# A change to a kernel

A Trainium2 kernel in raw Bass for eight cores. Each change is traced through the code before it is run; then its result is given, and at the end why.

## The inputs

From the reference program:

~~~python
D_MODEL = 2048
BATCH = 4
SEQ = 2048
DEPTH = 2
DEC_BATCH = 128
DEC_SEQ = 1
PAST_LEN = 16384
PAGE_SIZE = 128
HEAD_DIM = 128
POOL_WIDTH = D_MODEL // 4
POOL_WINDOWS = (2, 4, 8, 16)
POOL_GW = POOL_WIDTH // len(POOL_WINDOWS)
POOL_BUF = max(POOL_WINDOWS) - 1
CONV_WIDTH = (D_MODEL - POOL_WIDTH) // 2
CONF_K = 31
SC_WIDTH = D_MODEL - POOL_WIDTH - CONV_WIDTH
SC_K = 3
FFN_K = 3
D_FF = ((8 * D_MODEL // 3 + 255) // 256) * 256
PLE_DIM = 256
IN_COLS = POOL_WIDTH + 2 * CONV_WIDTH + 3 * SC_WIDTH
EPS = 1e-6
kernel_name = "hybrid_pool_conformer_shortconv_decoder_step"
def setup_inputs(seed: int = 0) -> dict:
    key = jax.random.key(seed)
    ks = jax.random.split(key, 32)
    f = jnp.float32
    nrm = lambda k, shape, s: jax.random.normal(k, shape, f) * s
    return {
        "x_prompt": nrm(ks[0], (BATCH, SEQ, D_MODEL), 1.0),
        "x_sample": nrm(ks[1], (DEC_BATCH, DEC_SEQ, D_MODEL), 1.0),
        "p_prompt": nrm(ks[2], (DEPTH, BATCH, SEQ, PLE_DIM), 1.0),
        "p_sample": nrm(ks[3], (DEPTH, DEC_BATCH, DEC_SEQ, PLE_DIM), 1.0),
        "state_pool": nrm(ks[4], (DEPTH, DEC_BATCH, POOL_BUF, POOL_WIDTH), 1.0),
        "state_conf": nrm(ks[5], (DEPTH, DEC_BATCH, CONF_K - 1, CONV_WIDTH), 0.5),
        "state_sc": nrm(ks[6], (DEPTH, DEC_BATCH, SC_K - 1, SC_WIDTH), 0.5),
        "state_ffn": nrm(ks[7], (DEPTH, DEC_BATCH, FFN_K - 1, 2 * D_FF), 1.0),
        "norm_mix": 1.0 + nrm(ks[8], (DEPTH, D_MODEL), 0.02),
        "w_in": nrm(ks[9], (DEPTH, D_MODEL, IN_COLS), D_MODEL ** -0.5),
        "w_pool": nrm(ks[10], (DEPTH, len(POOL_WINDOWS), POOL_GW, POOL_GW), POOL_GW ** -0.5),
        "pool_scale": 1.0 + nrm(ks[11], (DEPTH, POOL_WIDTH), 0.02),
        "conf_dw": nrm(ks[12], (DEPTH, CONF_K, CONV_WIDTH), CONF_K ** -0.5),
        "conf_dw_b": nrm(ks[13], (DEPTH, CONV_WIDTH), 0.02),
        "conf_ln_g": 1.0 + nrm(ks[14], (DEPTH, CONV_WIDTH), 0.02),
        "conf_ln_b": nrm(ks[15], (DEPTH, CONV_WIDTH), 0.02),
        "conf_pw": nrm(ks[16], (DEPTH, CONV_WIDTH, CONV_WIDTH), CONV_WIDTH ** -0.5),
        "conf_pw_b": nrm(ks[17], (DEPTH, CONV_WIDTH), 0.02),
        "sc_conv": nrm(ks[18], (DEPTH, SC_K, SC_WIDTH), SC_K ** -0.5),
        "w_out": nrm(ks[19], (DEPTH, D_MODEL, D_MODEL), D_MODEL ** -0.5),
        "norm_ffn": 1.0 + nrm(ks[20], (DEPTH, D_MODEL), 0.02),
        "w_up": nrm(ks[21], (DEPTH, D_MODEL, 2 * D_FF), D_MODEL ** -0.5),
        "ffn_conv": nrm(ks[22], (DEPTH, FFN_K, 2 * D_FF), FFN_K ** -0.5),
        "w_down": nrm(ks[23], (DEPTH, D_FF, D_MODEL), D_FF ** -0.5),
        "norm_ple": 1.0 + nrm(ks[24], (DEPTH, D_MODEL), 0.02),
        "ple_gate": nrm(ks[25], (DEPTH, D_MODEL, D_MODEL), D_MODEL ** -0.5),
        "ple_proj": nrm(ks[26], (DEPTH, PLE_DIM, D_MODEL), PLE_DIM ** -0.5),
        "norm_final": 1.0 + nrm(ks[27], (D_MODEL,), 0.02),
    }
~~~

## The kernel

This version passes the check below. Parts that the changes do not touch are left out, as marked.

~~~python
import numpy as np
from contextlib import ExitStack
from dataclasses import dataclass
import concourse.bass as bass
import concourse.mybir as mybir
from concourse.bass_utils import run_bass_kernel_spmd
F32 = mybir.dt.float32
BF16 = mybir.dt.bfloat16
AF = mybir.ActivationFunctionType
ALU = mybir.AluOpType
AX = mybir.AxisListType
L = 2
# ... lines 13 to 16 left out
NS = 16
TOK = 1024
HALO = 64
PE_ = HALO + TOK
W = PE_ + NS
# ... lines 22 to 26 left out
CUTS = (0, CUT1, CUT2, W)
WB = 376
# ... lines 29 to 32 left out
JO = (3, 4, 5, 0, 1, 2)
# ... lines 34 to 40 left out
TA_O = TB_O + 2 * WB
GB_O = TA_O + 2 * WB
D4_O = GB_O + W
# ... lines 44 to 47 left out
LNR_O = GB_O + W // 2
# ... lines 49 to 52 left out
HIN_O = ACC_O + 6 * (WB - 12)
# ... lines 54 to 70 left out
    def up(self, *event, by=1):
        self.n += by
        assert event not in self.seen, (self.name, event)
        self.seen[event] = self.n
        return self.handle, by
    def note(self, *event):
        self.seen[event] = self.n
    def at(self, *event):
        return self, self.known[event] if self.known is not None else 1
# ... lines 80 to 82 left out
    def wait_ge(self, signal, value):
        if self.passed.get(signal.name, 0) < value:
            self.e.wait_ge(signal.handle, value)
            self.passed[signal.name] = value
class Banks:
# ... lines 88 to 90 left out
    def take(self, key):
# ... lines 92 to 94 left out
        old, self.held[i] = self.held[i], key
        return i, old
# ... lines 97 to 105 left out
class Squares:
# ... lines 107 to 113 left out
    def sq(self, U, m, b, n):
        o = self.o + self.index[m, b] % self.nsq * (WB // 2)
        return U[:, o:o + WB // 2].bitcast(BF16)[:, 0:n]
# ... lines 117 to 119 left out
    def acc(self, U, b, n):
        o = self.o + self.nsq * WB // 2 + b * WB
        return U[:, o:o + n]
    def half(self, U, i, b, n):
        o = self.o + self.nsq * WB // 2 + 3 * WB + (2 * b + i) * (WB // 2)
        return U[:, o:o + WB // 2].bitcast(BF16)[:, 0:n]
# ... lines 126 to 143 left out
TILES = weight_tiles()
# ... lines 145 to 148 left out
SEMS = ["filled", "a_sq", "a_rstd", "a_gate", "a_row", "a_conv", "a_ln", "a_cat", "a_sc", "a_tap", "a_fin", "a_warm",
        "v_set", "v_row", "v_bank", "v_gate", "v_diag", "v_conv", "v_ln", "v_cat", "v_sc", "v_pool", "v_res", "v_hist", "v_tap", "v_act",
        "v_emb", "v_norm", "g_sum",
        "s_gain", "s_cst", "s_hist", "s_hp0", "s_hp1", "s_hs", "s_hf", "s_fo0", "s_fo1", "s_ns", "s_old", "s_wpl", "s_ptb", "s_ptw", "s_y0", "s_y1"]
SEMS += [f"s_rep{i}" for i in range(4)] + [f"s_hx{i}" for i in range(12)] + [f"s_w{i}" for i in range(NWB)]
def build_program(known):
# ... lines 155 to 157 left out
    xT = dt_in("xT", [128, KC * W])
    pT = dt_in("pT", [L, 128, 2, W])
# ... lines 160 to 172 left out
    yT = dt_out("yT", [128, KC * W])
# ... lines 174 to 179 left out
    with ExitStack() as es:
        sb = lambda n, shp, dt=F32: es.enter_context(nc.sbuf_tensor(n, shp, dt))
        h_t = sb("h", [128, KC * W])
        xa_t = sb("xa", [128, KC, W], BF16)
        xb_t = sb("xb", [128, KC, W], BF16)
        wb_t = sb("wb", [128, NWB, 2048], BF16)
        cst_t = sb("cstt", [128, NCST])
        rstd_t = sb("rstd", [128, W])
        ones_t = sb("ones", [128, 128], BF16)
# ... lines 189 to 191 left out
        U_t = sb("U", [128, NU])
        ps_t = es.enter_context(nc.psum_tensor("ps", [128, 8, 512], F32))
        signals = {n: Signal(n, es.enter_context(nc.semaphore(n)), known.seen[n] if known else None) for n in SEMS}
        (filled, a_sq, a_rstd, a_gate, a_row, a_conv, a_ln, a_cat, a_sc, a_tap, a_fin, a_warm,
         v_set, v_row, v_bank, v_gate, v_diag, v_conv, v_ln, v_cat, v_sc, v_pool, v_res, v_hist, v_tap, v_act,
         v_emb, v_norm, g_sum,
# ... lines 198 to 205 left out
        def span(s, b):
            return ((s, CUT1), (CUT1, CUT2), (CUT2, W))[b]
# ... lines 208 to 211 left out
        def cb(l, b):
            return span(32 * l + 30, b)
        def fb(l, b):
            return span(32 * l + 32, b)
        def cs(name, i0, n=1):
            return cst_t[:, COFF[name] + i0:COFF[name] + i0 + n]
        def Uf(o, n):
            return U_t[:, o:o + n]
        def Ub(o, n):
            return U_t[:, o:o + (n + 1) // 2].bitcast(BF16)[:, 0:n]
        def hv(t, k, n, lo, hi):
            b = 0 if lo < CUT1 else 1 if lo < CUT2 else 2
            c, w = CUTS[b], CUTS[b + 1] - CUTS[b]
            return t[:, KC * c + k * w:KC * c + (k + n) * w].rearrange("p (k w) -> p k w", k=n)[:, :, lo - c:hi - c]
        def h1(k, lo, hi):
            return hv(h_t, k, 1, lo, hi)[:, 0, :]
        def bank_of(key):
            return ps_t[:, banks.of(key), :]
        sq0 = lambda k, n: Ub(k * (WB // 2), n)
        tb = lambda i, n: Uf(TB_O + i * WB, n)
        ta = lambda i, n: Uf(TA_O + i * WB, n)
        Gb = lambda i: Ub(GB_O + i * (W // 2), W)
        sil_v = Ub(0, 6 * W).rearrange("p (j w) -> p j w", j=6)
        d4_v = Ub(D4_O, 1024)
# ... lines 236 to 241 stand in the diff
        psm = lambda i: Uf(i * (W - 30), W - 30)
        u_v = Uf(2 * (W - 30), W)
        pt_v = Uf(LNR_O, 16)
        ph_v = lambda i: Uf(LNR_O + 16 + i * 240, 240)
        acc_v = lambda i, a, n: Uf(ACC_O + (2 * i + a) * (WB - 12), n)
        acc2 = lambda i: Uf(ACC_O + 2 * i * (WB - 12), 2 * (WB - 12)).rearrange("p (a w) -> p a w", a=2)
        hin_v = Uf(HIN_O, 512)
        hcon = lambda i: Uf(HIN_O + 512 + i * 256, 256)
        fst = lambda i: Uf(HIN_O + 1024 + i * 288, 288)
        ptw_v = Ub(0, 2 * D).rearrange("p (k m) -> p k m", k=2)
        ptb_v = Ub(D, 2 * W).rearrange("p (k w) -> p k w", k=2)
        gs = lambda i, n: Uf(GS_O + i * (WB - 12), n)
        pg = lambda i, n: Uf(GS_O + (2 + i) * (WB - 12), n)
        rep = lambda l, i: CT[l][:, 12 * i:12 * i + 4, :]
        def conv_v(l):
            return CT[l][:, 4:16, :].rearrange("p k w -> p (k w)").bitcast(F32).rearrange("p (j w) -> p j w", j=6)
        def catv(l, k, lo, hi):
            if PHYS[k] is None:
                return Ub(SC0_O, W - 30)[:, lo - 32 * l - 30:hi - 32 * l - 30]
            return CT[l][:, PHYS[k], lo:hi]
        def row(l, what, k, b):
            if what == "x" and l or what == "p" and (k + b) % 2 == 0:
                return a_row.at(l, what, k, b)
            return v_row.at(l, what, k, b)
# ... lines 266 to 275 left out
        sums = lambda l, what: {"n": sums_n, "p": sums_p, "e": sums_x if l == 0 else sums_y}[what]
# ... lines 277 to 291 left out
        def conv_at(l, j, b):
            at = {(2, 2): 0, (3, 0): 1, (3, 2): 2} if l == 0 else {(1, 2): 0, (2, 2): 1, (3, 2): 2}
            return at.get((j, b), j - 1 if j > 3 and b == 2 else None)
# ... lines 295 to 298 left out
        def _(e):
            p = Lane(e)
            number = iter(range(len(TILES)))
            def weights(i):
                _, _, nt, _, nk = TILES[i]
                p.wait_ge(*s_w[i % NWB].at(i))
                return wb_t[:, i % NWB, 0:nt * nk * 128].rearrange("p (t k m) -> p t k m", t=nt, k=nk)
            def bank(key):
                i, old = banks.take(key)
                if old is not None:
                    p.wait_ge(*banks.free(old, signals))
                return ps_t[:, i, :]
            def chain(out, ks, lhs, rhs, first=True, key=None):
                for k in ks:
                    ins = e.matmul(out, lhsT=lhs(k), rhs=rhs(k), start=first and k == ks[0], stop=key is not None and k == ks[-1])
                if key is not None:
                    ins.then_inc(*filled.up(*key))
            def product(l, what, key, i, lo, hi, b, o=0, fresh=False):
                out, w = bank(key)[:, o:o + hi - lo], weights(i)
                step = 2 if fresh else KC
                for k in range(0, KC, step):
                    if fresh:
                        p.wait_ge(*row(l, what, k, b))
                        p.wait_ge(*row(l, what, k + 1, b))
                    chain(out, range(k, k + step), lambda c: w[:, 0, c, :], lambda c: XT[l][:, c, lo:hi],
                          k == 0, key if k + step == KC else None)
            def ones(l, what, b, s, o, hi_lo, part=None):
                n = hi_lo
                key = (l, "ss", what, b)
                direct = list(range(KC - s.nd, KC))
                out = (bank(key) if part != 1 else bank_of(key))[:, 0:n]
                if part != 1:
                    if s.split:
                        for i in range(2):
                            p.wait_ge(*g_sum.at(l, what, "half", i, b))
                            e.matmul(out, lhsT=ones_t[:], rhs=s.half(U_t, i, b, n), start=i == 0, stop=False)
                    else:
                        p.wait_ge(*g_sum.at(l, what, "acc", KC - s.nd - 1, b))
                        e.matmul(out, lhsT=onesf_t[:], rhs=s.acc(U_t, b, n), start=True, stop=False)
                todo = direct if part is None else direct[:-2] if part == 0 else direct[-2:]
                for m in todo:
                    p.wait_ge(*a_sq.at(l, what, m, b))
                    ins = e.matmul(out, lhsT=ones_t[:], rhs=s.sq(U_t, m, b, n), start=False, stop=m == KC - 1)
# ... lines 342 to 345 left out
            def first_pairs():
                ws = [next(number) for _ in range(4)]
                names = [("gb", 0), ("ga", 0), ("gb", 1), ("ga", 1)]
                def part(b, out, i, q):
# ... lines 350 to 352 left out
                    chain(out[:, 0:hi - lo], range(4 * q, 4 * q + 4), lambda k: w[:, 0, k, :], lambda k: xa_t[:, k, lo:hi], q == 0,
# ... lines 354 to 356 left out
                def squares(b, out, q):
# ... lines 358 to 360 left out
                    chain(out[:, 0:hi - lo], range(4 * q, 4 * q + 4), lambda k: ones_t[:], lambda k: sq0(k, hi - lo), q == 0, (0, "ss", "x", b) if q == 3 else None)
# ... lines 362 to 391 left out
            def conv(l, j):
                d = d4_v.rearrange("p (r c m) -> p r c m", r=8, c=4)
                rv = rep(l, ALT[j])
                for b in range(3):
                    lo, hi = cb(l, b)
                    hp = min(hi, PE_)
                    key = (l, "conv", j, b)
                    out = bank(key)
                    p.wait_ge(*v_diag.at(l, j))
                    for half in copied(l, j):
                        p.wait_ge(*half.at(l, j))
                    for r in range(8):
                        for c in range(4):
                            ins = e.matmul(out[32 * c:32 * c + 32, 0:hp - lo], lhsT=d[:, r, c, :], rhs=rv[:, c, lo - 4 * r:hp - 4 * r], start=r == 0, stop=r == 7)
                    ins.then_inc(*filled.up(*key))
            def pair(l, j):
                ws = [next(number) for _ in range(2)]
                for b in range(3):
                    lo, hi = zb(l, b)
                    for i, name in enumerate(("gb", "ga")):
                        product(l, "x", (l, name, j, b), ws[i], lo, hi, b, fresh=l == 1 and j == 0 and i == 0)
                        if b == 2:
                            filled.note("w", ws[i])
                        if l and (j, b, i) == (0, 1, 0):
                            ones(0, "e", 2, sums_x, 0, width(*fb(0, 2)))
                    if conv_at(l, j, b) is not None:
                        conv(l, conv_at(l, j, b))
            def triple(l, j, mids=None):
                ws = [next(number) for _ in range(3)]
                for b in range(3):
                    lo, hi = cb(l, b)
                    for i, (name, o) in enumerate((("sh", 2), ("sv", 2), ("sg", 0))):
                        product(l, "x", (l, name, j, b), ws[i], lo - o, hi, b)
                        if b == 2:
                            filled.note("w", ws[i])
                    if mids:
                        mids(b)
            def channels(l, what, b):
# ... lines 430 to 437 stand in the diff
                        channels(l, "var", c)
            def pointwise(l):
                for mp in range(3):
                    i = next(number)
                    for t in range(2):
                        for b in range(3):
                            lo, hi = cb(l, b)
                            key = (l, "pw", 2 * mp + t, b)
                            out, w = bank(key), weights(i)
                            p.wait_ge(*a_ln.at(l, "silu", 2, b))
                            chain(out[:, 0:hi - lo], range(6), lambda k: w[:, t, k, :], lambda k: sil_v[:, k, lo:hi], True, key)
                    filled.note("w", i)
            def pool_in(l, g):
                i = next(number)
                for b in range(3):
                    lo, hi = ub(l, b)
                    product(l, "x", (l, "u", g, b), i, lo, hi, b)
                filled.note("w", i)
            def pool_out(l, g):
                for b in range(3):
                    lo, hi = cb(l, b)
# ... lines 459 to 461 left out
                    p.wait_ge(*v_pool.at(l, "sample", g))
                    chain(out[:, 0:hi - lo], range(1), lambda k: wpl_v[:, g, :], lambda k: CT[l][:, PHYS[g], lo:hi], True, key)
# ... lines 464 to 469 left out
            def mix_out(l):
                order = list(range(4, KC)) + list(range(4))
                def one(i, m, b):
                    lo, hi = cb(l, b)
                    key = (l, "out", m, b)
                    out, w = bank(key)[:, 0:hi - lo], weights(i)
                    for n, k in enumerate(order):
# ... lines 477 to 489 left out
                for b in range(3):
                    for t in range(WTAIL):
                        one(ws[t], KC - WTAIL + t, b)
                        if b and t == 2:
                            ones(l, "n", b - 1, sums_n, 0, width(*cb(l, b - 1)))
            def up(l, q, js):
                ws = {j: [next(number) for _ in range(2)] for j in js}
                for b in range(3):
                    lo, hi = fb(l, b)
                    for j in js:
                        for a in range(2):
                            o = 2 if b and q else 0
                            product(l, "n", (l, "up", j, a, b), ws[j][a], lo if o else lo - 2, hi, b, o, fresh=not q and j == 0 and a == 0)
                            if b == 2:
                                filled.note("w", ws[j][a])
                            if (j, a, b) == (1, 0, 0):
                                ones(l, "n", 2, sums_n, 0, width(*cb(l, 2)))
            def down(l, q):
                for mp in range(KC // 2):
                    i = next(number)
                    for t in range(2):
                        for b in range(3):
# ... lines 512 to 515 left out
                            chain(out[:, 0:hi - lo], range(FGS[q]), lambda k: w[:, t, k, :], lambda k: CT[l][:, (FST[q] + k) % 16, lo:hi], True, key)
                    filled.note("w", i)
            def ffn(l):
                for q in range(len(FGS)):
# ... lines 520 to 523 left out
                    for n, j in enumerate(js):
# ... lines 525 to 529 left out
            def embed(l):
                s = sums(l, "e")
                def step(i, m, b):
# ... lines 533 to 538 left out
                    chain(out[:, 0:hi - lo], range(2), lambda k: ptw_v[:, k, m * 128:(m + 1) * 128], lambda k: ptb_v[:, k, lo:hi], True, key)
# ... lines 540 to 549 left out
                for n, b in enumerate(bs):
# ... lines 551 to 559 left out
            for l in range(L):
# ... lines 561 to 565 left out
                conv(l, 5)
                triple(l, 1, lambda b: channels(l, "mean", b))
# ... lines 568 to 583 left out
        def _(e):
# ... lines 585 to 592 left out
            def root(l, what, b, lo, hi):
                key = (l, "ss", what, b)
                a.wait_ge(*filled.at(*key))
                e.activation(out=rstd_t[:, lo:hi], in_=bank_of(key)[:, 0:hi - lo], func=AF.Ln, scale=1.0 / D, bias=EPS).then_inc(*a_rstd.up(l, what, "log", b))
                banks.freed(key, a_rstd)
                a.wait_ge(*a_rstd.at(l, what, "log", b))
                e.activation(out=rstd_t[:, lo:hi], in_=rstd_t[:, lo:hi], func=AF.Exp, scale=-0.5).then_inc(*a_rstd.up(l, what, b))
# ... lines 600 to 604 left out
            def send(l, j):
                g, rv, z = Gb(j % 2), rep(l, ALT[j]), 32 * l
                a.wait_ge(*v_gate.at(l, j, 2))
                if conv_before(j) is not None:
                    a.wait_ge(*filled.at(l, "conv", conv_before(j), 2))
# ... lines 610 to 613 left out
            def conv(l, j):
                for b in range(3):
                    lo, hi = cb(l, b)
                    hp = min(hi, PE_)
                    key = (l, "conv", j, b)
                    a.wait_ge(*filled.at(*key))
                    a.wait_ge(*s_cst.at())
                    e.activation(out=conv_v(l)[:, j, lo:hp], in_=bank_of(key)[:, 0:hp - lo], func=AF.Identity, bias=cs("cdb", l * 6 + j)).then_inc(*a_conv.up(l, j, b))
                    banks.freed(key, a_conv)
            def pair(l, j):
                for b in range(3):
                    if l and (j, b) == (0, 1):
                        root(0, "e", 2, *fb(0, 2))
                    if conv_at(l, j, b) is not None:
                        conv(l, conv_at(l, j, b))
                    sigmoid(l, j, b)
                send(l, j)
            def triple(l, j, mids=None):
                for b in range(3):
                    lo, hi = cb(l, b)
                    n = hi - lo
                    a.wait_ge(*v_sc.at(l, "v", j, b))
                    if triple_before(j, b):
                        a.wait_ge(*v_cat.at(l, "sc", *triple_before(j, b)))
                    e.activation(out=sct_c(b % 2)[:, 0:n], in_=sct_v(b % 2)[:, 2:2 + n], func=AF.Identity, scale=cs("scw", (l * 6 + j) * 3 + 2)).then_inc(*a_sc.up(l, j, b))
                    if mids:
# ... lines 640 to 645 stand in the diff
            def normed(l, b):
                if b == 0:
                    for c in range(3):
                        lo, hi = cb(l, c)
                        key = (l, "var", c)
                        a.wait_ge(*filled.at(*key))
                        e.activation(out=lnr_v(lo, hi), in_=bank_of(key)[:, 0:hi - lo], func=AF.Ln, scale=1.0 / 768, bias=EPS).then_inc(*a_ln.up(l, "log", c))
                        banks.freed(key, a_ln)
                        a.wait_ge(*a_ln.at(l, "log", c))
                        e.activation(out=lnr_v(lo, hi), in_=lnr_v(lo, hi), func=AF.Exp, scale=-0.5).then_inc(*a_ln.up(l, "rstd", c))
                lo, hi = cb(l, b)
                for j in JO:
                    a.wait_ge(*v_ln.at(l, "out", j, b))
                    e.activation(out=sil_v[:, j, lo:hi], in_=conv_v(l)[:, j, lo:hi], func=AF.Silu, scale=cs("lng", l * 6 + j), bias=cs("lnb", l * 6 + j)).then_inc(*a_ln.up(l, "silu", j, b))
            def pointwise(l):
                a.wait_ge(*a_ln.at(l, "silu", JO[-1], 2))
                for m in range(6):
                    for b in range(3):
                        lo, hi = cb(l, b)
                        key = (l, "pw", m, b)
                        a.wait_ge(*filled.at(*key))
                        e.activation(out=catv(l, 4 + m, lo, hi), in_=bank_of(key)[:, 0:hi - lo], func=AF.Identity, bias=cs("pwb", l * 6 + m)).then_inc(*a_cat.up(l, "pw", m, b))
                        banks.freed(key, a_cat)
            def pool_out(l, g):
                for b in range(3):
                    lo, hi = cb(l, b)
# ... lines 672 to 675 left out
            def square(l, what, m, b, lo, hi):
                s, n = sums(l, what), hi - lo
                if m == 0:
                    e.activation(out=s.acc(U_t, b, n), in_=h1(m, lo, hi), func=AF.Square).then_inc(*a_sq.up(l, what, m, b))
                    return
                if s.before(m, b):
                    om, ob = s.before(m, b)
                    if om < KC - s.nd:
                        a.wait_ge(*g_sum.at(l, what, "acc", om, ob))
                    else:
                        a.wait_ge(*filled.at(l, "ss", what, ob))
                e.activation(out=s.sq(U_t, m, b, n), in_=h1(m, lo, hi), func=AF.Square).then_inc(*a_sq.up(l, what, m, b))
            def mix_out(l):
                for m, b in OUT_ORDER:
                    if b and m == KC - WTAIL + 2:
                        root(l, "n", b - 1, *cb(l, b - 1))
                    a.wait_ge(*v_res.at(l, "out", m, b))
                    square(l, "n", m, b, *cb(l, b))
# ... lines 694 to 708 left out
            def silu(l, j, b, i3):
                lo, hi = fb(l, b)
                a.wait_ge(*(v_tap.at(l, j, "sample") if b == 2 else v_tap.at(l, j, 0, b)))
                e.activation(out=acc_v(i3, 0, hi - lo), in_=acc_v(i3, 0, hi - lo), func=AF.Silu).then_inc(*a_gate.up(l, "ffn", j, b))
            def ffn(l):
                behind = None
                for q in range(len(FGS)):
                    for js, b in up_steps(q):
                        for j in js:
                            if (q, j, b) == (0, 1, 0):
                                root(l, "n", 2, *cb(l, 2))
# ... lines 720 to 727 left out
            def embed(l):
# ... lines 729 to 739 left out
                for n, (m, b) in enumerate(order):
# ... lines 741 to 749 left out
                    if last and n == len(order) - 1:
                        a.wait_ge(*v_set.at("ones"))
                        e.activation(out=scr_t[:], in_=ones_t[:, 0:1], func=AF.Ln).then_inc(*a_warm.up())
# ... lines 753 to 755 left out
                if last:
                    root(l, "e", LAST[2], *fb(l, LAST[2]))
                    for i, (k, nk) in enumerate(END_ROWS):
# ... lines 759 to 762 left out
            for l in range(L):
# ... lines 764 to 782 left out
                conv(l, 5)
# ... lines 784 to 796 left out
        def _(e):
# ... lines 798 to 817 left out
                    banks.freed(key, v_bank)
            def mix(l, j, b):
                lo, hi = zb(l, b)
                n, i = hi - lo, (b + j) % 2
                v.wait_ge(*a_gate.at(l, j, b))
                v.wait_ge(*v_bank.at(l, "ga", j, b))
                if j > 1:
                    for half in copied(l, j - 2):
                        v.wait_ge(*half.at(l, j - 2))
                e.tensor_tensor(out=Gb(j % 2)[:, lo:hi], in0=ta(i, n), in1=tb(i, n), op=ALU.mult).then_inc(*v_gate.up(l, j, b))
                gated[i] = (l, j, b)
                if b == 2:
                    if l:
                        v.wait_ge(*s_ns.at(0))
                    o = PE_ - 30 - lo
                    e.tensor_tensor(out=ns_t[:, OFF_C + 46 * j:OFF_C + 46 * j + 46], in0=ta(i, n)[:, o:o + 46], in1=tb(i, n)[:, o:o + 46], op=ALU.mult).then_inc(*v_gate.up(l, j, "state"))
                    gated[i] = (l, j, "state")
            def diagonals(l, j):
                wide = cs("cd4", (l * 6 + j) * 32, 32).unsqueeze(2).broadcast_to([128, 32, 32])
                unit = cs("id4", 0, 32).unsqueeze(1).broadcast_to([128, 32, 32])
                v.wait_ge(*s_cst.at())
# ... lines 839 to 851 stand in the diff
                v.wait_ge(*s_hist.at(l, j))
                e.tensor_tensor(out=p3, in0=p3, in1=cs("cdh", o, 30).unsqueeze(1).broadcast_to([128, 16, 30]), op=ALU.mult).then_inc(*v_conv.up(l, "taps", j))
                v.wait_ge(*v_conv.at(l, "taps", j))
                e.tensor_reduce(out=r1_v, in_=p3, axis=AX.X, op=ALU.add).then_inc(*v_conv.up(l, "sum", j))
                v.wait_ge(*v_conv.at(l, "sum", j))
                v.wait_ge(*v_gate.at(l, j, "state"))
                e.scalar_tensor_tensor(out=r1_v, in0=ns_t[:, OFF_C + 46 * j + 30:OFF_C + 46 * j + 46], scalar=cs("cdh", o + 30), in1=r1_v,
                                       op0=ALU.mult, op1=ALU.add).then_inc(*v_conv.up(l, "now", j))
                v.wait_ge(*v_conv.at(l, "now", j))
                e.tensor_scalar(out=conv_v(l)[:, j, PE_:W], in0=r1_v, scalar1=cs("cdb", l * 6 + j), scalar2=None, op0=ALU.add).then_inc(*v_conv.up(l, "sample", j))
                v.wait_ge(*v_conv.at(l, "sample", j))
# ... lines 863 to 869 stand in the diff
                        diagonals(l, diag_at(l, j, b))
            def short_state(l):
                s4 = shs_v.rearrange("p (j k b) -> p j k b", j=6, k=2)
                v.wait_ge(*s_hs.at(l))
                e.tensor_tensor(out=s4, in0=s4, in1=cs("scw", l * 18, 18).rearrange("p (j k) -> p j k", j=6)[:, :, 0:2].unsqueeze(3).broadcast_to([128, 6, 2, 16]),
                                op=ALU.mult).then_inc(*v_hist.up(l, "short", 0))
                v.wait_ge(*v_hist.at(l, "short", 0))
                e.tensor_tensor(out=s4[:, :, 0, :], in0=s4[:, :, 0, :], in1=s4[:, :, 1, :], op=ALU.add).then_inc(*v_hist.up(l, "short", 1))
            def triple(l, j, mids=None):
                o = (l * 6 + j) * 3
                s4 = shs_v.rearrange("p (j k b) -> p j k b", j=6, k=2)
                for b in range(3):
                    lo, hi = cb(l, b)
                    n = hi - lo
                    npr = min(hi, PE_) - lo
                    V, cv = sct_v(b % 2), sct_c(b % 2)
                    key = (l, "sh", j, b)
                    v.wait_ge(*filled.at(*key))
                    v.wait_ge(*rstd_x(l, b))
                    v.wait_ge(*(v_cat.at(l, "sc", *((j, b - 1) if b else (j - 1, 2))) if b or j else v_gate.at(l, 5, "state")))
                    e.tensor_tensor(out=sct_h[:, 0:n + 2], in0=bank_of(key)[:, 0:n + 2], in1=rstd_t[:, lo - 2:hi], op=ALU.mult).then_inc(*v_bank.up(*key))
# ... lines 891 to 903 left out
                    for k in (1, 0):
                        if k == 0:
                            v.wait_ge(*v_sc.at(l, "tap", j, b, 1))
                        e.scalar_tensor_tensor(out=cv[:, 0:npr], in0=V[:, k:k + npr], scalar=cs("scw", o + k), in1=cv[:, 0:npr], op0=ALU.mult, op1=ALU.add).then_inc(*v_sc.up(l, "tap", j, b, k))
                    if b == 2:
                        e.tensor_copy(out=ns_t[:, OFF_S + 18 * j:OFF_S + 18 * j + 18], in_=V[:, npr:npr + 18]).then_inc(*v_sc.up(l, "state", j))
                        v.wait_ge(*v_hist.at(l, "short", 1))
                        e.tensor_tensor(out=cv[:, npr:n], in0=cv[:, npr:n], in1=s4[:, j, 0, :], op=ALU.add).then_inc(*v_sc.up(l, "sample", j))
                        v.wait_ge(*v_sc.at(l, "sample", j))
# ... lines 913 to 916 left out
            def centred(l, b):
                lo, hi = cb(l, b)
                key = (l, "mean", b)
                v.wait_ge(*filled.at(*key))
                for j in JO:
                    e.scalar_tensor_tensor(out=conv_v(l)[:, j, lo:hi], in0=bank_of(key)[:, 0:hi - lo], scalar=-1.0 / 768, in1=conv_v(l)[:, j, lo:hi],
                                           op0=ALU.mult, op1=ALU.add).then_inc(*v_ln.up(l, "mean", j, b))
                banks.freed(key, v_ln)
            def normed(l, b):
                lo, hi = cb(l, b)
                v.wait_ge(*a_ln.at(l, "rstd", 2))
                for j in JO:
                    v.wait_ge(*a_ln.at(l, "sq", j, b))
                    e.tensor_tensor(out=conv_v(l)[:, j, lo:hi], in0=conv_v(l)[:, j, lo:hi], in1=lnr_v(lo, hi), op=ALU.mult).then_inc(*v_ln.up(l, "out", j, b))
            def pointwise(l):
                for m in range(6):
                    lo = cb(l, 0)[0]
                    v.wait_ge(*a_cat.at(l, "pw", m, 0))
                    e.tensor_tensor(out=catv(l, 4 + m, lo, HALO), in0=catv(l, 4 + m, lo, HALO), in1=cs("mask", lo, HALO - lo), op=ALU.mult).then_inc(*v_cat.up(l, "mask", m))
            def pool_in(l, g):
                for b in range(3):
# ... lines 938 to 940 left out
                    if g < 3:
                        v.wait_ge(*v_pool.at(l, "sample", g + 1))
                    e.tensor_tensor(out=u_v[:, lo:hi], in0=bank_of(key)[:, 0:hi - lo], in1=rstd_t[:, lo:hi], op=ALU.mult).then_inc(*v_bank.up(*key))
                    banks.freed(key, v_bank)
            def pool_sums(l, g):
                w, z, c0 = POOLW[g], 32 * l, 32 * l + 30
                v.wait_ge(*v_bank.at(l, "u", g, 2))
                e.tensor_copy(out=ns_t[:, OFF_P + 31 * g:OFF_P + 31 * g + 31], in_=u_v[:, PE_ - 15:W]).then_inc(*v_pool.up(l, "state", g))
                src, so = u_v, 0
                for i in range(g + 1):
# ... lines 951 to 954 left out
                    e.tensor_tensor(out=dst[:, lo - 14:PE_ - 14], in0=src[:, lo - so:PE_ - so], in1=src[:, lo - sh - so:PE_ - sh - so], op=ALU.add).then_inc(*v_pool.up(l, "sum", g, i))
                    src, so = dst, 14
                d, hist = CT[l][:, PHYS[g], c0:W], ph_v(g % 2)
                v.wait_ge(*v_pool.at(l, "sum", g, g))
                e.scalar_tensor_tensor(out=d[:, 0:PE_ - c0], in0=src[:, c0 - so:PE_ - so], scalar=1.0 / w, in1=u_v[:, c0:PE_], op0=ALU.mult, op1=ALU.subtract).then_inc(*v_pool.up(l, "mean", g))
                e.tensor_tensor(out=pt_v, in0=src[:, HALO - so:HALO - so + 16], in1=cs("invc", 16 * g, 16), op=ALU.mult).then_inc(*v_pool.up(l, "few", g))
                v.wait_ge(*v_pool.at(l, "few", g))
                e.tensor_tensor(out=d[:, HALO - c0:HALO - c0 + 16], in0=pt_v, in1=u_v[:, HALO:HALO + 16], op=ALU.subtract).then_inc(*v_pool.up(l, "first", g))
                v.wait_ge(*s_hp[g % 2].at(l, g))
                v.wait_ge(*v_pool.at(l, "first", g))
                e.tensor_reduce(out=pt_v, in_=hist.rearrange("p (s b) -> p s b", b=16)[:, 16 - w:15, :].rearrange("p s b -> p b s"), axis=AX.X, op=ALU.add).then_inc(*v_pool.up(l, "hist", g))
                v.wait_ge(*v_pool.at(l, "hist", g))
                e.tensor_tensor(out=pt_v, in0=pt_v, in1=u_v[:, PE_:W], op=ALU.add).then_inc(*v_pool.up(l, "window", g))
                v.wait_ge(*v_pool.at(l, "window", g))
                e.scalar_tensor_tensor(out=d[:, PE_ - c0:W - c0], in0=pt_v, scalar=1.0 / w, in1=u_v[:, PE_:W], op0=ALU.mult, op1=ALU.subtract).then_inc(*v_pool.up(l, "sample", g))
            def add(l, key, m, b, lo, hi):
                v.wait_ge(*filled.at(*key))
                e.tensor_tensor(out=h1(m, lo, hi), in0=bank_of(key)[:, 0:hi - lo], in1=h1(m, lo, hi), op=ALU.add).then_inc(*v_res.up(*key))
                banks.freed(key, v_res)
            def norm_rows(l, b, ks):
                lo, hi = cb(l, b)
# ... lines 976 to 979 left out
            def mix_out(l):
                for m, b in OUT_ORDER:
                    add(l, (l, "out", m, b), m, b, *cb(l, b))
# ... lines 983 to 985 left out
            def ffn_hist(l, q):
# ... lines 987 to 992 left out
                if q > 1:
                    v.wait_ge(*v_tap.at(l, FST[q - 1] - 1, "sample"))
                e.tensor_tensor(out=hcon(q % 2)[:, 0:32 * nj].rearrange("p (q b) -> p q b", b=16), in0=h5[:, :, 0, :], in1=h5[:, :, 1, :], op=ALU.add).then_inc(*v_hist.up(l, "ffn", q))
            def taps(l, q, j, b, behind):
# ... lines 997 to 1000 left out
                for i in range(2):
# ... lines 1002 to 1012 left out
                    for k in (1, 0):
                        if k == 0:
                            v.wait_ge(*v_tap.at(l, j, i, b, 1))
                        ins = e.scalar_tensor_tensor(out=acc_v(i3, i, npr), in0=out[:, k:k + npr], scalar=cs("ffw", o + 3 * i + k), in1=acc_v(i3, i, npr), op0=ALU.mult, op1=ALU.add)
# ... lines 1017 to 1026 left out
                if b == 2:
# ... lines 1028 to 1030 left out
                    e.tensor_tensor(out=av[:, :, npr:n], in0=av[:, :, npr:n], in1=hcon(q % 2)[:, ho:ho + 32].rearrange("p (a b) -> p a b", a=2), op=ALU.add).then_inc(*v_tap.up(l, j, "sample"))
                return j, b, i3
            def act(l, j, b, i3):
                lo, hi = fb(l, b)
                v.wait_ge(*a_gate.at(l, "ffn", j, b))
                v.wait_ge(*(v_tap.at(l, j, "sample") if b == 2 else v_tap.at(l, j, 1, b)))
                e.tensor_tensor(out=CT[l][:, j % 16, lo:hi], in0=acc_v(i3, 0, hi - lo), in1=acc_v(i3, 1, hi - lo), op=ALU.mult).then_inc(*v_act.up(l, j, b))
            def down(l, q):
                for m, b in DOWN_ORDER:
                    lo, hi = fb(l, b)
                    add(l, (l, "down", q, m, b), m, b, lo, hi)
# ... lines 1042 to 1044 left out
            def ffn(l):
                behind, left = None, list(range(0, KC, 4))
                for q in range(len(FGS)):
                    ffn_hist(l, q)
                    for n, (js, b) in enumerate(up_steps(q)):
# ... lines 1050 to 1066 left out
            def embed(l):
                order = ple_order(l)
                def rest(n):
# ... lines 1070 to 1079 left out
                    e.tensor_tensor(out=h1(m, lo, hi), in0=pg(n % 2, w), in1=h1(m, lo, hi), op=ALU.add).then_inc(*v_emb.up(l, "h", m, b))
                for n, (m, b) in enumerate(order):
# ... lines 1082 to 1099 left out
            e.memset(ones_t[:], 1.0).then_inc(*v_set.up("ones in bfloat16"))
            e.memset(onesf_t[:], 1.0).then_inc(*v_set.up("ones"))
            for l in range(L):
# ... lines 1103 to 1107 left out
                    gate(0, 0, 0)
                    mix(0, 0, 0)
                    first_rows(1, 0)
                    gate(0, 1, 0)
                    first_rows(1, 1)
                    mix(0, 1, 0)
                    first_rows(1, 2)
                    first_rows(1, 3)
                    first_rows(2, 0)
                    gate(0, 0, 1)
                    first_rows(2, 1)
                    mix(0, 0, 1)
                    gate(0, 1, 1)
                    first_rows(2, 2)
                    mix(0, 1, 1)
                    first_rows(2, 3)
                    gate(0, 0, 2)
                    gate(0, 1, 2)
                    mix(0, 0, 2)
                    mix(0, 1, 2)
                for j in range(0 if l else 2, 6):
# ... lines 1129 to 1135 stand in the diff
                pointwise(l)
                pool_in(l, 3)
                pool_sums(l, 3)
                triple(l, 4)
                pool_in(l, 2)
                pool_sums(l, 2)
                pool_in(l, 1)
                pool_sums(l, 1)
                pool_in(l, 0)
                pool_sums(l, 0)
                triple(l, 5)
                mix_out(l)
                ffn(l)
                embed(l)
        @block.gpsimd
        def _(e):
            g = Lane(e)
            number = iter(range(len(TILES)))
            def load():
# ... lines 1155 to 1160 stand in the diff
                if i >= NWB:
# ... lines 1162 to 1167 stand in the diff
            def pool_weights(l):
                if l:
                    g.wait_ge(*filled.at(0, "ss", "p", 2))
                e.dma_start(out=wpl_v, in_=w_pool[l * 512:(l + 1) * 512, :].rearrange("(g c) d -> c g d", c=128)).then_inc(*s_wpl.up(l, by=16))
            def embedding(l):
                z = 32 * l
                g.wait_ge(*filled.at(l, "ss", "n", 2))
                e.dma_start(out=ptw_v, in_=ple_proj[l * 256:(l + 1) * 256, :].rearrange("(k p) m -> p k m", p=128)).then_inc(*s_ptw.up(l, by=16))
                e.dma_start(out=ptb_v[:, :, z:W], in_=pT[l, :, :, z:W]).then_inc(*s_ptb.up(l, by=16))
            def sum_of(l, what, m, b, n):
                s = sums(l, what)
                if m == 0 or m >= KC - s.nd:
                    return
                acc, sq = s.acc(U_t, b, n), s.sq(U_t, m, b, n)
                g.wait_ge(*a_sq.at(l, what, m, b))
                if m > 1:
                    g.wait_ge(*g_sum.at(l, what, "acc", m - 1, b))
                split = s.split and m == KC - s.nd - 1
                if split:
                    if what == "p":
                        for i in range(2):
                            g.wait_ge(*s_fo[i].at(l, 4 + i))
                    e.tensor_tensor(out=s.half(U_t, 0, b, n), in0=acc, in1=sq, op=ALU.add).then_inc(*g_sum.up(l, what, "half", 0, b))
                    g.wait_ge(*g_sum.at(l, what, "half", 0, b))
                e.tensor_tensor(out=acc, in0=acc, in1=sq, op=ALU.add).then_inc(*g_sum.up(l, what, "acc", m, b))
                if split:
                    g.wait_ge(*g_sum.at(l, what, "acc", m, b))
                    e.tensor_tensor(out=s.half(U_t, 1, b, n), in0=acc, in1=s.half(U_t, 0, b, n), op=ALU.subtract).then_inc(*g_sum.up(l, what, "half", 1, b))
            def mix_out(l):
                for m, b in OUT_ORDER:
                    lo, hi = cb(l, b)
# ... lines 1199 to 1215 left out
            def embed(l):
                order = ple_order(l)
                for n, (m, b) in enumerate(order):
# ... lines 1219 to 1235 left out
        def _(e):
            s = Lane(e)
            def send(l, j, halves):
                g, rv, z = Gb(j % 2), rep(l, ALT[j]), 32 * l
                s.wait_ge(*v_gate.at(l, j, 2))
                if conv_before(j) is not None:
                    s.wait_ge(*filled.at(l, "conv", conv_before(j), 2))
# ... lines 1243 to 1246 left out
            def conv_state(l, j):
                if j:
                    s.wait_ge(*v_conv.at(l, "sum", j - 1))
                elif l:
# ... lines 1251 to 1254 left out
            def pool_state(l, g):
                if g < 2:
                    s.wait_ge(*v_pool.at(l, "hist", g + 2))
                else:
                    s.wait_ge(*v_ln.at(l, "out", JO[-1], 2))
# ... lines 1260 to 1274 left out
            for b in range(3):
                w = CUTS[b + 1] - CUTS[b]
                for q in range(4):
                    o, n = KC * CUTS[b] + 4 * q * w, 4 * w
# ... lines 1279 to 1282 left out
            for l in range(L):
# ... lines 1284 to 1288 left out
                for j in range(1 if l else 2, 6):
                    for b in range(3):
                        c = conv_at(l, j, b)
# ... lines 1292 to 1310 left out
            for i, (k, nk) in enumerate(END_ROWS):
# ... lines 1312 to 1334 left out
def prepare_inputs(inp):
# ... lines 1336 to 1379 left out
    def cols(prompt, half, sample):
        t0 = half * TOK - HALO
        lead = prompt[t0:t0 + HALO] if half else np.zeros_like(prompt[0:HALO])
        return _fm(np.concatenate([lead, prompt[t0 + HALO:t0 + HALO + TOK], sample], 0))
    in_maps = []
    for c in range(NCORE):
        b, half = c // 2, c % 2
        sl = slice(NS * c, NS * (c + 1))
        m = dict(shared)
        xc = cols(x_prompt[b], half, x_sample[sl, 0])
        m["xT"] = np.concatenate([xc[:, :, CUTS[i]:CUTS[i + 1]].reshape(128, -1) for i in range(3)], 1)
        m["pT"] = np.stack([cols(p_prompt[l, b], half, p_sample[l, sl, 0]) for l in range(L)], 0)
# ... lines 1392 to 1397 left out
        for g, w in enumerate(POOLW):
            for i in range(16):
                invc[g, i] = 1.0 / min(w, half * TOK + i + 1)
        cc[:, COFF["invc"]:COFF["invc"] + 64] = invc.reshape(1, 64)
        cc[:, COFF["mask"]:COFF["mask"] + HALO] = float(half)
# ... lines 1403 to 1405 left out
def assemble(results):
# ... lines 1407 to 1416 left out
    for c in range(NCORE):
        r = results[c]
        b, half = c // 2, c % 2
        sl = slice(NS * c, NS * (c + 1))
        yc = np.asarray(r["yT"])
        Y = _unfm(np.concatenate([yc[:, KC * CUTS[i]:KC * CUTS[i + 1]].reshape(128, KC, -1) for i in range(3)], 2)[:, :, HALO:])
        y_prompt[b, half * TOK:(half + 1) * TOK] = Y[0:TOK]
# ... lines 1424 to 1430 left out
        for l in range(L):
# ... lines 1432 to 1434 left out
            if half == 1:
# ... lines 1436 to 1456 left out
~~~

## The check

Each version is built for the chip and then run in the instruction-level simulator with its race detector on. The run must end, and the outputs must be finite and agree with the reference within bounds. A version can fail by a data race, a semaphore race, a deadlock, NaN or inf, wrong values, a read of memory that it has not written, or a refusal by the build. The simulator fills memory that was never written with NaN and refuses most reads of bytes that still belong to an earlier tile. The race detector takes semaphore waits and drains, with what follows from them, as order. Queue order serves between TensorE's matmuls and transposes, except in the row-tile case below; on another engine it does not order a compute instruction's write after an earlier compute instruction's read, whatever the distance. It also counts as data races, when nothing orders them, two engines on one PSUM bank and 32-partition quadrant, reads included; two matmuls from different row tiles of one tiling mode into one bank and quadrant; and two Pool instructions in which different Q7 cores both read or both write the same 16 partitions, the cores being counted from each operand's start partition. A wait on an engine's compute instruction covers its earlier compute instructions. Most reads of SBUF or PSUM bytes last written under another tensor's name are refused, padding included.

## Change 1, to the kernel above

~~~diff
--- before.py
+++ after.py
@@ -236,6 +236,10 @@
         hst_v, r1_v, shs_v = Uf(HST_O, 480), Uf(R1_O, 16), Uf(SHS_O, 192)
         wpl_v = Ub(WPL_O, 512).rearrange("p (g d) -> p g d", g=4)
         lnr_v = lambda lo, hi: Uf(LNR_O + lo, hi - lo)
+        mean_acc = lambda lo, hi: Uf(3 * (W // 2) + lo, hi - lo)
+        mean_half = lambda i, lo, hi: sil_v[:, 1 + i, lo:hi]
+        var_acc = lambda b, n: Uf(LNR_O + CUTS[b], n)
+        var_half = lambda i, b, n: Ub((LNR_O + W + 16, LNR_O + CUTS[2])[b] + i * (WB // 2), n)
         sct_h = Uf(TB_O, WB + 2)
         sct_v = lambda i: Uf(TB_O + (1 + i) * (WB + 2), WB + 2)
         sct_c = lambda i: Uf(TB_O + 3 * (WB + 2) + i * WB, WB)
@@ -430,8 +434,16 @@
                 lo, hi = cb(l, b)
                 key = (l, what, b)
                 out = bank(key)
-                p.wait_ge(*(v_conv.at(l, "cast", 5, b) if what == "mean" else a_ln.at(l, "sq", 2, b)))
-                chain(out[:, 0:hi - lo], range(6), lambda k: ones_t[:], lambda k: sil_v[:, k, lo:hi], True, key)
+                n = hi - lo
+                if what == "mean":
+                    p.wait_ge(*g_sum.at(l, "mean half", 1, b))
+                    chain(out[:, 0:n], range(2), lambda k: ones_t[:], lambda k: mean_half(k, lo, hi), True, key)
+                elif b < 2:
+                    p.wait_ge(*g_sum.at(l, "var half", 1, b))
+                    chain(out[:, 0:n], range(2), lambda k: ones_t[:], lambda k: var_half(k, b, n), True, key)
+                else:
+                    p.wait_ge(*a_ln.at(l, "sq", 2, b))
+                    chain(out[:, 0:n], range(6), lambda k: ones_t[:], lambda k: sil_v[:, k, lo:hi], True, key)
             def variances(l, b):
                 if b == 0:
                     for c in range(3):
@@ -640,6 +652,7 @@
                         mids(b)
             def centred(l, b):
                 lo, hi = cb(l, b)
+                a.wait_ge(*g_sum.at(l, "mean half", 1, 2))
                 for j in JO:
                     a.wait_ge(*v_ln.at(l, "mean", j, b))
                     e.activation(out=sil_v[:, j, lo:hi], in_=conv_v(l)[:, j, lo:hi], func=AF.Square).then_inc(*a_ln.up(l, "sq", j, b))
@@ -839,13 +852,6 @@
                 if j:
                     v.wait_ge(*filled.at(l, "conv", j - 1, 2))
                 e.tensor_tensor(out=d4_v.rearrange("p (q m) -> p q m", q=32), in0=unit, in1=wide, op=ALU.mult).then_inc(*v_diag.up(l, j))
-            def conv(l, j):
-                for b in range(3):
-                    lo, hi = cb(l, b)
-                    if b == 2:
-                        sample(l, j)
-                    v.wait_ge(*a_conv.at(l, j, b))
-                    e.tensor_copy(out=sil_v[:, j, lo:hi], in_=conv_v(l)[:, j, lo:hi]).then_inc(*v_conv.up(l, "cast", j, b))
             def sample(l, j):
                 o = (l * 6 + j) * 31
                 p3 = hst_v.rearrange("p (s b) -> p b s", b=16)
@@ -863,7 +869,7 @@
             def pair(l, j):
                 for b in range(3):
                     if conv_at(l, j, b) is not None:
-                        conv(l, conv_at(l, j, b))
+                        sample(l, conv_at(l, j, b))
                     gate(l, j, b)
                     mix(l, j, b)
                     if diag_at(l, j, b) is not None:
@@ -1129,7 +1135,7 @@
                     pair(l, j)
                 short_state(l)
                 triple(l, 0, lambda b: diagonals(l, 5) if b == 0 else None)
-                conv(l, 5)
+                sample(l, 5)
                 triple(l, 1, lambda b: centred(l, b))
                 triple(l, 2, lambda b: normed(l, b))
                 triple(l, 3)
@@ -1155,6 +1161,12 @@
                 i = next(number, None)
                 if i is None:
                     return
+                l, n = divmod(i, len(TILES) // L)
+                if n in (12, 14, 16, 18, 21):
+                    mean_sums(l, {12: 1, 14: 2, 16: 3, 18: 4, 21: 5}[n])
+                if n == 21:
+                    for b in range(2):
+                        var_sums(l, b)
                 name, t, nt, k0, nk = TILES[i]
                 if i in (1, 4):
                     g.wait_ge(*s_hx[2 if i == 1 else 9].at())
@@ -1162,6 +1174,41 @@
                     g.wait_ge(*filled.at("w", i - NWB))
                 src = mats[name][t:t + nt, :, k0 * 128:(k0 + nk) * 128].rearrange("t p c -> p t c")
                 e.dma_start(out=wb_t[:, i % NWB, 0:nt * nk * 128].rearrange("p (t c) -> p t c", t=nt), in_=src).then_inc(*s_w[i % NWB].up(i, by=16))
+            def mean_sums(l, j):
+                for b in range(3):
+                    lo, hi = cb(l, b)
+                    acc, new = mean_acc(lo, hi), conv_v(l)[:, j, lo:hi]
+                    if j == 1:
+                        g.wait_ge(*a_conv.at(l, 0, b))
+                    else:
+                        g.wait_ge(*g_sum.at(l, "mean", j - 1, b))
+                    g.wait_ge(*a_conv.at(l, j, b))
+                    if b == 2:
+                        g.wait_ge(*v_conv.at(l, "sample", j))
+                    if j == 5:
+                        e.tensor_tensor(out=mean_half(0, lo, hi), in0=acc, in1=new, op=ALU.add).then_inc(*g_sum.up(l, "mean half", 0, b))
+                        g.wait_ge(*g_sum.at(l, "mean half", 0, b))
+                    e.tensor_tensor(out=acc, in0=acc if j > 1 else conv_v(l)[:, 0, lo:hi], in1=new, op=ALU.add).then_inc(*g_sum.up(l, "mean", j, b))
+                    if j == 5:
+                        g.wait_ge(*g_sum.at(l, "mean", j, b))
+                        e.tensor_tensor(out=mean_half(1, lo, hi), in0=acc, in1=mean_half(0, lo, hi), op=ALU.subtract).then_inc(*g_sum.up(l, "mean half", 1, b))
+            def var_sums(l, b):
+                lo, hi = cb(l, b)
+                n = hi - lo
+                acc = var_acc(b, n)
+                for i, j in enumerate(JO):
+                    g.wait_ge(*a_ln.at(l, "sq", j, b))
+                    if i == 0:
+                        continue
+                    if i > 1:
+                        g.wait_ge(*g_sum.at(l, "var", i - 1, b))
+                    new, old = sil_v[:, j, lo:hi], acc if i > 1 else sil_v[:, JO[0], lo:hi]
+                    if i == 5:
+                        e.tensor_tensor(out=var_half(0, b, n), in0=acc, in1=new, op=ALU.add).then_inc(*g_sum.up(l, "var half", 0, b))
+                        g.wait_ge(*g_sum.at(l, "var half", 0, b))
+                    e.tensor_tensor(out=acc, in0=old, in1=new, op=ALU.add).then_inc(*g_sum.up(l, "var", i, b))
+                g.wait_ge(*g_sum.at(l, "var", 5, b))
+                e.tensor_tensor(out=var_half(1, b, n), in0=acc, in1=var_half(0, b, n), op=ALU.subtract).then_inc(*g_sum.up(l, "var half", 1, b))
             def loads(n):
                 for _ in range(n):
                     load()
~~~

### Trace

**Step 1. Hunks in order.**
- Views on `U_t`: `mean_acc` (fp32 at word 3·(W//2)+lo), `mean_half` (slots 1 and 2 of `sil_v`), `var_acc` and `var_half` (from `LNR_O`).
- TensorE `channels`: mean and var b<2 take two bf16 halves after `g_sum` waits; var b=2 keeps six squares. Bank keys are unchanged.
- ScalarE `centred`: one extra wait, `"mean half", 1, 2`.
- VectorE: `conv` (wait on `a_conv`, cast into `sil_v`, event `"cast"`) goes; `pair` and the main loop call `sample` directly.
- GpSimd `load`: sums are hooked at n = 12, 14, 16, 18, 21; `mean_sums` and `var_sums` are added.

**Step 2. Numbers.** W = 64+1024+16 = 1104, so W//2 = 552. `CUT1` and `CUT2` are left out, but `acc_v` has WB-12 = 364 words per slot and `fb` spans (CUT1,CUT2) and (CUT2,W), while x blocks fit WB = 376. Since 376+364+364 = 1104, the cuts are 376 and 740.

**Step 3. Do `mean_acc` and `mean_half` overlap?** `sil_v` slot j holds words 552j to 552j+552. The halves take words 552 to 1656, and the accumulator takes 1656 to 2760, which are slots 3 and 4. They are disjoint.

Earlier owners of words 0 to 3312 are `sq0` (layer 0) and `ptw_v`/`ptb_v` (layer 1), all read by TensorE. `g.wait_ge(*a_conv.at(l, 0, b))` and the wait on `a_conv(l, j, b)` follow a convolution queued after those reads. That closes the first write.

**Step 4. `mean_sums`, by hand.** With j=1, b=0, the inputs are `conv_v` 0 and 1 after both `a_conv` events, and acc is written. With j=3, the wait on `"mean", 2, b` precedes the in-place add. With j=5, half 0 reads acc, its event is waited for, acc is overwritten, `"mean", 5` is waited for, and half 1 is the difference. Every same-engine write after a read has a wait. At b=2, `v_conv.at(l, "sample", j)` covers columns 1088 to 1104; for j=1 it also covers sample 0, an earlier VectorE instruction. All operands are SBUF, fp32 or bf16, start partition 0, as in the `sum_of` adds.

**Step 5. Who overwrites what those sums read?** VectorE `centred` changes `conv_v` after `filled (l,"mean",b)`, which follows half 1 of b and all earlier GpSimd compute. ScalarE squares of b=0 in slots 3 and 4 land on words of `mean_acc` belonging to other blocks. The new wait on `"mean half", 1, 2` is the last GpSimd event of the mean, so acc is dead by then. Slots 1 and 2 are rewritten only in columns of b, after `v_ln "mean"`, hence after TensorE read them. No race remains there.

**Step 6. Variance layout, relative to `LNR_O`.** acc 0 is 0–346 (layer 0), acc 1 is 376–740, half pair 1 is 740–1116, half pair 0 starts at 1120 and ends at 1496. All are disjoint.

Does `lnr_v` tread on live parts? For c=0 it writes 30–376 after `filled var 0`, when acc 0 is dead; acc 1 is untouched. For c=1 it writes 376–740 after `filled var 1`. For c=2 it writes 740–1104 over half pair 1, which TensorE has read by then. Each order is carried by `a.wait_ge(*filled.at(*key))`.

**Step 7. Other owners of that stretch.** `LNR_O` = GB_O+552 is `Gb(1)`; D4_O = GB_O+1104 holds 512 words; the halves end at D4_O+944. Squares follow `v_ln "mean"`, which follows TensorE's mean after conv 5. Conv 5 had waited for the copies of `Gb(1)`, and it finished reading `d4_v`. `sample(l, 5)` also precedes `centred` on VectorE, so `hst_v` is dead.

The lines placing `HST_O`, `R1_O` and `SHS_O` are left out. If they follow D4 in the order named, HST covers D4+512 to D4+992, and `shs_v`, still read by the triples, is clear. The wait of `conv_state(1, 0)` is also left out; the old `lnr_v`, reaching D4+552, would already overlap HST in that layout. Pool history waits on `v_ln "out"`, later than all of this.

**Step 8. The removed `a_conv` waits on VectorE.** What else did they order? `sample` writes `conv_v` 4, columns 1088 on, which lie in CT slot 13, columns 1072 on. A convolution using rep 1 reads slots 12 to 15 up to column 1088. ScalarE writes `conv_v` 4 block 0 while conv 4 still runs, so conv 4 cannot itself use rep 1; conv 5 likewise must use rep 0. The last possible reader is conv 3. VectorE waited `filled (conv, 3, 2)` in `diagonals(l, 4)`. That call must precede `sample(l, 4)`, because formerly VectorE waited there on conv 4, which needs `v_diag`. For sample 5, `diagonals(l, 5)` sits in triple 0. Later writes over rep 0 in triple 1 follow `filled (l,"sh",1,b)`, queued after conv 5 on TensorE. The cover survives. `r1_v` reuse still ends with the wait on `"sample"`.

**Step 9. Can the hooks stall the weight stream for ever?** Tiles per layer: pairs 0–11, triple 0 12–14, triple 1 15–17, triple 2 18–20, triple 3 21–23. n=12 needs conv 1, run by pair 3 at the latest (tiles to 7). n=14 needs conv 2 (pair 3). n=16 needs conv 3 (tiles 8, 9). n=18 needs conv 4 (10, 11). n=21 needs conv 5 (after 14), then the squares of triple 1 (tiles to 17). All are loaded earlier.

The hidden constant matters: TensorE at triple 1, b=0 awaits the mean halves, produced only after load 20 issues. Load 20 waits `filled "w", 20 - NWB`, and tile 15 is noted only at b=2 of triple 1. Thus NWB of 5 or less would deadlock, and 6 or more is safe. NWB is left out. `if i in (1, 4)` for initial loads shows no more than a handful. The hooks fit NWB = 6: load 21 is then the first to wait on tile 15. A far larger NWB would push n=12 into layer 0's embed; 4 KiB a slot beside about 141 KB of h, xa and xb, and U on top of them, rules that out.

**Step 10. Variance consumers.** TensorE var 0 and 1 come in triple 2 after the GpSimd halves; var 2 waits on `sq, 2`, and `JO` ends with 2. `silu` overwrites squares only after `rstd` 2, hence after every var sum. No cycle shows.

**Step 11. Values.** bf16 high plus bf16 residual summed by ones gives nearly the fp32 sum; this is closer than the old bf16 casts. Bounds should hold.

**Step 12. Forecast.** No printed line leaves a fault. The riskiest access is ScalarE's squares over `mean_acc`, closed by `a.wait_ge(*g_sum.at(l, "mean half", 1, 2))`. The residual doubts are the unseen NWB (deadlock) and the unseen offsets (race). A pass is expected.

Verdict before the run: it passes the check (chance of passing: 76 in 100).

### Result

The version passed the check. It also gave the right result on a Trainium2 chip.

## Why change 1 passed

A near version failed with a data race:

~~~text
RaceCondition: Single-core race (core 0)
READ(U) without proper synchronization with prior op WRITE(U) which is Pool instruction #61, but this READ is only synchronized with Pool instructions through #54.
Prior Instruction I-34812 :  PL TensorTensor out=[dt.bfloat16@U_set+12592:[[16544, 128], [1, 364]]] in=[dt.float32@U_set+5744:[[8272, 128], [1, 364]], dt.bfloat16@U_set+12216:[[16544, 128], [1, 364]]] op=AluOpType.subtract  update:S[g_sum]++1
[cut]
~~~

From that version to this one:

~~~diff
--- before.py
+++ after.py
@@ -240,5 +240,5 @@
         mean_half = lambda i, lo, hi: sil_v[:, 1 + i, lo:hi]
         var_acc = lambda b, n: Uf(LNR_O + CUTS[b], n)
-        var_half = lambda i, b, n: Ub((LNR_O + W, LNR_O + CUTS[2])[b] + i * (WB // 2), n)
+        var_half = lambda i, b, n: Ub((LNR_O + W + 16, LNR_O + CUTS[2])[b] + i * (WB // 2), n)
         sct_h = Uf(TB_O, WB + 2)
         sct_v = lambda i: Uf(TB_O + (1 + i) * (WB + 2), WB + 2)
~~~

The easiest break was the packing of the variance halves. `LNR_O` is word 5368: the message's accumulator at fp32 5744 is `LNR_O + CUTS[1]` = 5368 + 376. Block 1's half 0, bf16 12216, is word 6108 = `LNR_O` + 740. Its half 1, bf16 12592, is word 6296; with 364 values it fills words 6296 to 6477.

The near version began block 0's halves at `LNR_O + W` = 6472, so the last six words of block 1's half 1 fell on block 0's half 0. Pool #61 is block 1's subtraction. `var_sums` issues seven instructions per block, so #54 is block 0's subtraction. The reader is likely the TensorE sum of block 0, whose only new wait is `g_sum.at(l, "var half", 1, b)` with b = 0. The cut message does not name it.

The deciding rule is in the message: a read must be ordered with the write of the same bytes. The code gives block 1's write no wait on block 0's sum. `LNR_O + W + 16` starts the pair at 6488, past block 1's slot end at 6484, so the two blocks need no order. The layout, not a wait, keeps this right.

The trace in hindsight. The forecast was right. Step 6 decided it: pair 1 at 740–1116 and pair 0 from 1120 are "disjoint". Step 12 instead ranked the squares over `mean_acc` as riskiest.

Step 5 is false in "belonging to other blocks": in layer 0, block 0's slot 3 square covers `mean_acc` words 15–188, which include block 0's own 30–188; only slot 4 reaches block 1. The added wait covers both.

Step 3's owner list is incomplete: `psm` and `u_v` also lie in words 0 to 3252, and `ptb_v` ends at 3152.

Left-out lines or guesses carried the HST placement (7), `ALT` (8) and NWB (9). The run settles that neither a race nor a deadlock arises from them, without giving their values.

To carry over. When per-block scratch is packed into a shared buffer and one block's sums run on without waiting for another block's reader, compute every slot's start and end in words, tail slots included, and check that no two blocks overlap.
